# A change to a kernel

A Trainium2 kernel in Tile. Each change is traced through the code before it is run; then its result is given, and at the end why.

## The inputs

From the reference program:

~~~python
D_MODEL = 1024
BATCH = 1
SEQ = 256
DEPTH = 1
CHUNK = 64
CONV_CH = D_MODEL
CONV_K = 31
D_INNER = 2 * D_MODEL
HEAD_DIM = 64
N_HEADS = D_INNER // HEAD_DIM
N_GROUPS = 8
HEADS_PER_GROUP = N_HEADS // N_GROUPS
D_STATE = 128
SSM_CONV_K = 4
XBC_CH = D_INNER + 2 * N_GROUPS * D_STATE
FFN_HIDDEN = ((8 * D_MODEL // 3 + 255) // 256) * 256
RMS_EPS = 1e-6
LN_EPS = 1e-5
OFF_Z = 2 * CONV_CH
OFF_XBC = OFF_Z + D_INNER
OFF_DT = OFF_XBC + XBC_CH
OFF_GATE = OFF_DT + N_HEADS
IN_COLS = OFF_GATE + 2 * D_MODEL
LRU_HEADS = 16
LRU_HEAD_DIM = 64
D_LRU = LRU_HEADS * LRU_HEAD_DIM
SC_GROUPS = 8
SC_GROUP_DIM = 64
D_SC = SC_GROUPS * SC_GROUP_DIM
D_MIX = D_LRU + D_SC
D_IN = 2 * D_LRU + 3 * D_SC
LRU_CONV_WIDTH = 4
SC_CONV_WIDTH = 3
RG_C = 8.0
D_FF = 3 * D_MODEL
FFN_CONV_WIDTH = 3
EPS = 1e-6
_drawn_inputs = setup_inputs
def setup_inputs(seed=0):
    out = dict(first_inputs(seed))
    for name, value in second_inputs(seed + 1).items():
        if name != "x":
            out[name + "_2"] = value
    return out
def setup_inputs(seed=0):
    import zlib
    import numpy as np
    out = dict(_drawn_inputs(seed))
    spreads = {}
    factors = {'gate_b': 8.0,
     'glu_b': 4.783,
     'conv_ln_b': 5.726,
     'conv_pw_b': 3.452,
     'ssm_conv_b': 2.689,
     'norm1_g_2': 5.926,
     'lru_conv_b_2': 27.568,
     'lru_ba_2': 64.0,
     'lru_bx_2': 64.0,
     'norm2_g_2': 46.376,
     'final_g_2': 7.493}
    for name, (base, spread) in spreads.items():
        noise = np.random.default_rng([zlib.crc32(name.encode()), seed]).standard_normal(out[name].shape)
        drawn = base * np.exp(spread * noise) if base else spread * noise
        out[name] = jnp.asarray(drawn.astype(out[name].dtype))
    for name, factor in factors.items():
        out[name] = (out[name] * factor).astype(out[name].dtype)
    return out
~~~

## The kernel

This version passes the check below.

~~~python
from collections import deque
from contextlib import ExitStack, contextmanager
from functools import partial
import concourse.bass as bass
import concourse.tile as tile
from concourse import mybir
from concourse._compat import with_exitstack
F32 = mybir.dt.float32
F32R = mybir.dt.float32r
BF16 = mybir.dt.bfloat16
AF = mybir.ActivationFunctionType
ALU = mybir.AluOpType
PSUM = bass.MemoryType.PSUM
P = 128
T = 256
DM = 1024
FH = 2816
DFF = 3072
RMS_EPS = 1e-6
LN_EPS = 1e-5
OFF_Z, OFF_XBC, OFF_DT, OFF_GATE = 2048, 4096, 8192, 8224
AHEAD = 1
WARM = 8
DTLATE = 15.0
WHOLE = (0, 14, 38, 40)
ROUNDS = 1
VERBOSE = 0
MIX = 1.0
PIECE = 4
THIN = (56, 57, 58, 90, 91, 92, 110, 111, 112)
REST = 3.0
FINE = 1
UBUFS = 30
NPROD = (4, 4, 4, 4)
LATER = 200.0
RATE = 1.5
DELAY = 2
XLATE = 0.0
SOON = 20.0
TOL = 100.0
TABLE_US = 8.0
COLS = [
    ("mix_pre_g", 8), ("glu_b", 16), ("conv_dw_w", 31 * 8), ("conv_dw_b", 8),
    ("conv_ln_g", 8), ("conv_ln_b", 8), ("conv_pw_b", 8), ("ssm_conv_w", 4 * 32),
    ("ssm_conv_b", 32), ("gate_b", 16), ("d_skip", 16), ("ssm_norm_g", 16),
    ("dt_bias", 1), ("a_log", 1),
    ("lru_conv_w_2", 4 * 8), ("lru_conv_b_2", 8), ("lru_ba_2", 8), ("lru_bx_2", 8),
    ("lru_lambda_2", 8), ("sc_conv_w_2", 3 * 4), ("ffn_conv_w_2", 3 * 48),
]
COFF, _n = {}, 0
for _name, _w in COLS:
    COFF[_name] = _n
    _n += _w
NCOL = _n
K8 = [(0, 4), (4, 4)]
K12 = [(8, 4), (0, 4), (4, 4)]
K22 = [(0, 2)] + [(k, 4) for k in range(2, 22, 4)]
K24 = [(k, 4) for k in range(0, 24, 4)]
K_ID, K_LOW, K_MASK, K_E, K_SEL, K_N = 0, 128, 256, 384, 416, 432
def free_size(ap):
    n = 1
    for d in ap.shape[1:]:
        n *= d
    return n
def cost_ns(eng, method, args, kw):
    out = args[0]
    n = free_size(out)
    if eng == "pe":
        if method == "transpose":
            return 0.8333 * n
        lhs = args[1]
        if lhs.dtype == BF16:
            return 0.4167 * n
        if lhs.dtype == F32R:
            return (0.4167 if n >= 256 else 1.6667) * n
        return (1.6667 if free_size(lhs) > 64 else 0.9) * n
    if eng == "act":
        t = (51 if args[1].space == PSUM else 93) + 0.8333 * n
        t += 93 * sum(isinstance(kw.get(k), bass.AP) for k in ("bias", "scale"))
        return t + (92 if "accum_out" in kw else 0)
    if eng == "dve":
        if method == "scalar_tensor_tensor":
            return (129 if isinstance(args[2], bass.AP) else 67) + 1.042 * n
        if method == "tensor_scalar":
            return (129 if isinstance(args[2], bass.AP) else 67) + 0.52 * n
        if method in ("tensor_copy", "memset"):
            return 67 + 0.52 * n
        return 67 + (6.3 if method == "reciprocal" else 1.042) * n
    return 100 + 0.9 * n
class Op:
    __slots__ = ("i", "eng", "ns", "calls", "prio", "deps", "tiles", "func", "dma")
class Recorder:
    LATENCY = 130.0
    TABLES = {AF.Exp: 1, AF.Sigmoid: 2, AF.Silu: 3, AF.Gelu_apprx_tanh: 4, AF.Sqrt: 5}
    def __init__(self, nc):
        self.nc, self.ops, self.clock, self.offset, self.group = nc, [], 0.0, 0.0, None
        self.seen, self.open = {}, False
        self.tensors = {}
    def engine(self, key, eng):
        return Engine(self, key, eng)
    @contextmanager
    def shift(self, us):
        old, self.offset = self.offset, self.offset + us
        yield
        self.offset = old
    @contextmanager
    def block(self):
        self.open, self.group = True, None
        yield
        self.open, self.group = False, None
    def region(self, ap):
        t = ap.tensor
        row = 1
        for d in t.shape[1:]:
            row *= d
        if ap.space == PSUM:
            return (0, 128, 0, row)
        p, f = divmod(ap.offset, row)
        last = f + sum((n - 1) * s for s, n in ap.ap[1:])
        return (p, p + ap.ap[0][1], f, last + 1)
    def add(self, key, eng, method, args, kw):
        outs = [args[0]] + ([kw["accum_out"]] if "accum_out" in kw else [])
        ins = [x for x in (*args[1:], *(v for k, v in kw.items() if k != "accum_out")) if isinstance(x, bass.AP)]
        dma = method == "dma_start"
        ns = 60.0 if dma else cost_ns(key, method, args, kw)
        if self.open and self.group is not None:
            op = self.group
            op.ns += ns
        else:
            op = Op()
            op.i, op.eng, op.ns, op.calls, op.deps, op.tiles = len(self.ops), key, ns, [], set(), set()
            op.prio = self.clock + self.offset
            op.func = args[2] if key == "act" and not dma else None
            op.dma = 0
            self.ops.append(op)
            self.group = op
        if dma:
            op.dma = 4 * free_size(args[0]) * args[0].shape[0]
        op.calls.append((eng, method, args, kw))
        if key == "pe":
            self.clock += ns / 1000
        for aps, w in ((ins, False), (outs, True)):
            for ap in aps:
                t = ap.tensor
                if not hasattr(t, "tag_meta"):
                    continue
                self.tensors[t.name] = t
                op.tiles.add(t.name)
                r = self.region(ap)
                kept = []
                for o, q, ow in self.seen.setdefault(t.name, []):
                    hit = q[0] < r[1] and r[0] < q[1] and q[2] < r[3] and r[2] < q[3]
                    if hit and (w or ow) and o != op.i:
                        op.deps.add(o)
                    inside = r[0] <= q[0] and q[1] <= r[1] and r[2] <= q[2] and q[3] <= r[3]
                    if not (w and inside):
                        kept.append((o, q, ow))
                if (op.i, r, w) not in kept:
                    kept.append((op.i, r, w))
                self.seen[t.name] = kept
    def links(self):
        ops = self.ops
        self.succ = [[] for _ in ops]
        for o in ops:
            for d in o.deps:
                self.succ[d].append(o.i)
        self.uses, self.order, self.where = {}, {}, {}
        for o in ops:
            for t in sorted(o.tiles):
                if t not in self.uses:
                    self.where[t] = self.tensors[t].tag
                    self.order.setdefault(self.where[t], []).append(t)
                self.uses[t] = self.uses.get(t, 0) + 1
    def place(self, prio):
        ops, succ, where = self.ops, self.succ, self.where
        n = len(ops)
        users, order = dict(self.uses), {k: list(v) for k, v in self.order.items()}
        slots = {}
        for t, tag in where.items():
            slots.setdefault(tag, [(0.0, k, ()) for k in range(self.tensors[t].tag_meta.bufs)])
        wait = [len(o.deps) for o in ops]
        ready, end, start = [0.0] * n, [0.0] * n, [0.0] * n
        self.after = [[] for _ in ops]
        placed, mine_of, touched, number = set(), {}, {}, 1000
        free, able = {}, {}
        for o in ops:
            able.setdefault(o.eng, set())
            free[o.eng] = 0.0
            if not wait[o.i]:
                able[o.eng].add(o.i)
        table, dma_free = 0, 0.0
        out = []
        def slot_time(new):
            s = 0.0
            for tag in {where[t] for t in new}:
                mine = [t for t in new if where[t] == tag]
                earlier = min(order[tag].index(t) for t in mine)
                if len(slots[tag]) < earlier + len(mine):
                    return None
                s = max(s, sorted(slots[tag])[len(mine) - 1][0])
            return s
        while len(out) < n:
            best = None
            for e, ids in able.items():
                cand = []
                low = None
                for i in ids:
                    s = max(free[e], ready[i])
                    if best is not None and s > best[0] + TOL:
                        continue
                    if low is not None and s > low + TOL:
                        continue
                    new = [t for t in ops[i].tiles if t not in placed]
                    if new:
                        q = slot_time(new)
                        if q is None:
                            continue
                        s = max(s, q)
                    if low is None or s < low:
                        low = s
                    cand.append((s, i))
                pick = None
                for s, i in cand:
                    if s <= low + TOL:
                        p = prio[i]
                        if e == "act" and self.TABLES.get(ops[i].func, table) != table:
                            p += TABLE_US
                        if pick is None or (p, i) < pick[:2]:
                            pick = (p, i, s)
                if pick and (best is None or pick[2] < best[0]):
                    best = (pick[2], pick[1], e)
            if best is None:
                raise RuntimeError("no instruction can be placed")
            s, i, e = best
            o = ops[i]
            ns = o.ns
            if e == "act":
                f = self.TABLES.get(o.func)
                if f is not None and f != table:
                    table, ns = f, ns + 1283
                elif o.func == AF.Tanh and table in (0, 5):
                    table, ns = 1, ns + 1283
            start[i], free[e] = s, s + ns
            end[i] = s + ns
            if o.dma:
                dma_free = max(dma_free, s + 1500) + o.dma / 360
                end[i] = dma_free + 500
            able[e].discard(i)
            for t in o.tiles - placed:
                placed.add(t)
                tag = where[t]
                k = min(slots[tag])
                slots[tag].remove(k)
                order[tag].remove(t)
                for j in k[2]:
                    self.after[j].append(i)
            for t in o.tiles:
                users[t] -= 1
                touched.setdefault(t, []).append(i)
                if not users[t]:
                    number += 1
                    slots[where[t]].append((max(end[j] for j in touched[t]) + 50, number, tuple(touched[t])))
            for j in succ[i]:
                lat = 0.0 if ops[j].eng == e == "pe" else self.LATENCY
                ready[j] = max(ready[j], end[i] + lat)
                wait[j] -= 1
                if not wait[j]:
                    able[ops[j].eng].add(j)
            out.append(o)
        self.span, self.start, self.end_of = max(end), start, end
        return out
    def latest(self):
        ops, late, cursor = self.ops, {}, {}
        for o in sorted(ops, key=lambda o: (-self.end_of[o.i], -o.i)):
            t = cursor.get(o.eng, self.span)
            for j in self.succ[o.i]:
                t = min(t, late[j] - (0.0 if ops[j].eng == o.eng == "pe" else self.LATENCY))
            for j in self.after[o.i]:
                if j in late:
                    t = min(t, late[j] - 50)
            hold = self.end_of[o.i] - self.start[o.i]
            late[o.i] = t - hold
            cursor[o.eng] = t - (60.0 if o.dma else hold)
        return [late[o.i] / 1000 for o in ops]
    def schedule(self):
        self.links()
        prio = [o.prio for o in self.ops]
        best, out = None, None
        for k in range(ROUNDS):
            got = self.place(prio)
            if VERBOSE: print(k, self.span)
            if best is None or self.span < best:
                best, out, keep = self.span, got, (self.start, self.end_of)
            late = self.latest()
            prio = [MIX * l + (1 - MIX) * p for l, p in zip(late, prio)]
        self.span, (self.start, self.end_of) = best, keep
        return out
    def issue(self, call):
        eng, method, args, kw = call
        return getattr(eng, method)(*args, **kw)
    def run(self, tc):
        with tc.manual_schedule():
            for o in self.schedule():
                for call in o.calls:
                    self.issue(call)
class Engine:
    def __init__(self, rec, key, eng):
        self.rec, self.key, self.eng = rec, key, eng
    def __getattr__(self, method):
        return partial(self.put, method)
    def put(self, method, *args, **kw):
        self.rec.add(self.key, self.eng, method, args, kw)
@with_exitstack
def block_kernel(ctx: ExitStack, tc: tile.TileContext, a: dict, out: bass.AP):
    nc = tc.nc
    rec = Recorder(nc)
    act, dve, pe = rec.engine("act", nc.scalar), rec.engine("dve", nc.vector), rec.engine("pe", nc.tensor)
    sync, pool = rec.engine("sp", nc.sync), rec.engine("pool", nc.gpsimd)
    cp = ctx.enter_context(tc.tile_pool(name="cp", bufs=1))
    wp = ctx.enter_context(tc.tile_pool(name="wp", bufs=3))
    hp = ctx.enter_context(tc.tile_pool(name="hp", bufs=4))
    bp = ctx.enter_context(tc.tile_pool(name="bp", bufs=7))
    tp = ctx.enter_context(tc.tile_pool(name="tp", bufs=9))
    sp = ctx.enter_context(tc.tile_pool(name="sp", bufs=16))
    cvp = ctx.enter_context(tc.tile_pool(name="cvp", bufs=4))
    prp = ctx.enter_context(tc.tile_pool(name="prp", bufs=2))
    up = ctx.enter_context(tc.tile_pool(name="up", bufs=UBUFS))
    pa = ctx.enter_context(tc.tile_pool(name="pa", bufs=4, space=PSUM))
    pm = ctx.enter_context(tc.tile_pool(name="pm", bufs=4, space=PSUM))
    cnt = [0]
    def nm(s):
        cnt[0] += 1
        return f"{s}{cnt[0]}"
    def u(dt=F32, shape=(P, 2, T)):
        return up.tile(list(shape), dt, tag="u", name=nm("u"))
    def big(dt=F32, shape=(P, DM)):
        return bp.tile(list(shape), dt, tag="b", name=nm("b"))
    def row(dt=F32, shape=(64, T)):
        return tp.tile(list(shape), dt, tag="t", name=nm("t"))
    def small(n):
        return sp.tile([P, n], F32, tag="s", name=nm("s"))
    def acc():
        return pa.tile([P, 2, T], F32, tag="acc", name=nm("acc"))
    def misc(shape=(P, 2, T), dt=F32):
        return pm.tile(list(shape), dt, tag="m", name=nm("m"))
    def flat(t):
        return t.rearrange("p a b -> p (a b)")
    units = []
    def cols_unit(w, k0, nk, c0):
        units.append((nk, [(slice(0, 512), w[k0 * P:(k0 + nk) * P, c0:c0 + 512])]))
    def pair_unit(w, k0, nk, c0, c1):
        units.append((nk, [
            (slice(0, 256), w[k0 * P:(k0 + nk) * P, c0:c0 + 256]),
            (slice(256, 512), w[k0 * P:(k0 + nk) * P, c1:c1 + 256]),
        ]))
    w_in, w_in_2 = a["w_in"], a["w_in_2"]
    for g in range(4):
        for k in (0, 4):
            pair_unit(w_in, k, 4, 256 * g, 1024 + 256 * g)
    def w_in_group(c):
        for k in (0, 4):
            cols_unit(w_in, k, 4, c)
    for g in range(4):
        w_in_group(OFF_XBC + 2048 + 512 * g)
    for g in range(4):
        w_in_group(OFF_Z + 512 * g)
        w_in_group(OFF_XBC + 512 * g)
    for g in range(4):
        w_in_group(OFF_GATE + 512 * g)
    for g in range(2):
        for k in (0, 4, 8, 12):
            cols_unit(a["ssm_out_w"], k, 4, 512 * g)
    for g in range(2):
        for k in (0, 4):
            cols_unit(a["conv_pw_w"], k, 4, 512 * g)
    for k in (0, 4):
        for c in range(2):
            cols_unit(a["w_out"], k, 4, 512 * c)
    for g in range(11):
        for k in (0, 4):
            pair_unit(a["w_gate_up"], k, 4, 256 * g, FH + 256 * g)
    for k, n in K22:
        for c in range(2):
            cols_unit(a["w_down"], k, n, 512 * c)
    for c in (1024, 0, 512, 2560, 3072, 2048, 1536):
        for k in (0, 4):
            cols_unit(w_in_2, k, 4, c)
    for k, n in K12:
        for c in range(2):
            cols_unit(a["w_out_2"], k, n, 512 * c)
    for g in range(12):
        for k in (0, 4):
            pair_unit(a["w_up_2"], k, 4, 256 * g, DFF + 256 * g)
    for k, n in K24:
        for c in range(2):
            cols_unit(a["w_down_2"], k, n, 512 * c)
    wt = {}
    fine = set(THIN)
    issued, taken = [0], [0]
    def ahead(n):
        while issued[0] < min(n, len(units)):
            i = issued[0]
            nk, parts = units[i]
            raw = wp.tile([P, 4, 512], F32, tag="raw", name=f"raw{i}")
            if i in WHOLE:
                n = 2 if i == 0 else nk
                for k in range(0, nk, n):
                    for cs, src in parts:
                        sync.dma_start(raw[:, k:k + n, cs], src[k * P:(k + n) * P].rearrange("(k p) c -> p k c", p=P))
                wt[i] = (raw, None, nk)
                issued[0] += 1
                continue
            hi = wp.tile([P, 4, 512], F32R, tag="hi", name=f"hi{i}")
            lo = wp.tile([P, 4, 512], F32R, tag="lo", name=f"lo{i}")
            for cs, src in parts:
                sync.dma_start(raw[:, :nk, cs], src.rearrange("(k p) c -> p k c", p=P))
            n = PIECE if issued[0] not in fine else FINE
            for k in range(0, nk, n):
                ks = slice(k, min(k + n, nk))
                act.activation(hi[:, ks], raw[:, ks], AF.Copy)
                dve.tensor_tensor(lo[:, ks], raw[:, ks], hi[:, ks].bitcast(F32), ALU.subtract)
            wt[i] = (hi, lo, nk)
            issued[0] += 1
    def take():
        i = taken[0]
        taken[0] += 1
        ahead(i + 1 + AHEAD)
        return wt.pop(i)
    def fit(o, x):
        return o.rearrange("p (t n) -> p t n", t=2) if len(x.shape) == 3 else o
    def half(x, t):
        return x[:, t] if len(x.shape) == 3 else x[:, t * P:(t + 1) * P]
    steps, credit = deque(), [0.0]
    def hook():
        credit[0] += RATE
        while steps and credit[0] >= 1.0:
            steps.popleft()()
            credit[0] -= 1.0
        credit[0] = min(credit[0], RATE)
    def mm3(ps, lh, ll, rh, rl, start, stop):
        pe.matmul(ps, lh, rh, start=start, stop=False, skip_group_check=True)
        pe.matmul(ps, ll, rh, start=False, stop=False, skip_group_check=True)
        pe.matmul(ps, lh, rl, start=False, stop=stop, skip_group_check=True)
    def a_group(h, nu, hw=None):
        ps = (acc(), acc())
        for i in range(nu):
            hi, lo, nk = take()
            last = i == nu - 1
            if lo is None:
                for k in range(nk):
                    for b in range(2):
                        with rec.block():
                            for c in (2 * b, 2 * b + 1):
                                pe.matmul(ps[b][:, c % 2], hi[:, k, c * P:(c + 1) * P], hw[4 * i + k],
                                          start=i == 0 and k == 0 and c % 2 == 0, stop=last and k == nk - 1, skip_group_check=True)
                    hook()
                continue
            for c in range(4):
                cs = slice(c * P, (c + 1) * P)
                o = fit(ps[c // 2][:, c % 2], h[0][0])
                with rec.block():
                    for k in range(nk):
                        hh, hl = h[4 * i + k]
                        s0 = i == 0 and k == 0 and c % 2 == 0
                        pe.matmul(o, hi[:, k, cs], hh, start=s0, stop=False, skip_group_check=True)
                        pe.matmul(o, hi[:, k, cs], hl, start=False, stop=False, skip_group_check=True)
                with rec.block():
                    for k in range(nk):
                        pe.matmul(o, lo[:, k, cs], h[4 * i + k][0], start=False, stop=last and k == nk - 1, skip_group_check=True)
                hook()
        return ps
    def b_part(o, w, h, k0, t, first, last):
        hi, lo, nk = w
        with rec.block():
            for k in range(nk):
                hh, hl = h[k0 + k]
                pe.matmul(o, half(hh, t), hi[:, k], start=first and k == 0, stop=False, skip_group_check=True)
                pe.matmul(o, half(hl, t), hi[:, k], start=False, stop=False, skip_group_check=True)
        with rec.block():
            for k in range(nk):
                pe.matmul(o, half(h[k0 + k][0], t), lo[:, k], start=False, stop=last and k == nk - 1, skip_group_check=True)
    def b_pair(h):
        w = [take(), take()]
        ps = [flat(acc()) for _ in range(2)]
        for t in range(2):
            for i in range(2):
                b_part(ps[t], w[i], h, 4 * i, t, i == 0, i == 1)
        return ps
    def b_all(h, k_units, done):
        ps = [[flat(acc()) for _ in range(2)] for _ in range(2)]
        for i, (k0, _) in enumerate(k_units[:-1]):
            for c in range(2):
                w = take()
                for t in range(2):
                    b_part(ps[t][c], w, h, k0, t, i == 0, False)
        w = [take(), take()]
        warm = small(1)
        act.activation(warm, w[0][0][:, 0, 0:1].bitcast(F32), AF.Sqrt, scale=0.0)
        for t in range(2):
            for c in range(2):
                b_part(ps[t][c], w[c], h, k_units[-1][0], t, False, True)
            done(t, ps[t])
    def split(src):
        hi, lo = u(F32R), u(F32R)
        act.activation(hi, src, AF.Copy)
        dve.tensor_tensor(lo, src, hi.bitcast(F32), ALU.subtract)
        return [(hi[:, i], lo[:, i]) for i in range(2)]
    def new_h():
        hi, lo = [[hp.tile([P, 2, 4, P], F32R, tag="h", name=nm("h")) for _ in range(2)] for _ in range(2)]
        return hi, lo, [(hi[k // 4][:, :, k % 4], lo[k // 4][:, :, k % 4]) for k in range(8)]
    xt = [big(), big()]
    kc = cp.tile([P, K_N], F32, name="kc")
    pc = cp.tile([P, NCOL], F32, name="pc")
    sync.dma_start(kc[:, :P], a["consts"][:, :P])
    act.dma_start(xt[0], a["x"][:P, :])
    sync.dma_start(xt[1], a["x"][P:, :])
    act.dma_start(pc[:, :8], a["cols"][:, :8])
    ahead(1)
    sync.dma_start(kc[:, P:], a["consts"][:, P:])
    sync.dma_start(pc[:, 8:], a["cols"][:, 8:])
    def col(name, i, rows=P):
        return pc[:rows, COFF[name] + i:COFF[name] + i + 1]
    ident = kc[:, K_ID:K_ID + P]
    low = kc[:, K_LOW:K_LOW + P]
    ones = cp.tile([P, P], F32, name="ones")
    dve.memset(ones, 1.0)
    eps = cp.tile([P, 3], F32, name="eps")
    dve.memset(eps[:, 0:1], RMS_EPS)
    dve.memset(eps[:, 1:2], LN_EPS)
    dve.memset(eps[:, 2:3], 4.0 * RMS_EPS)
    idb = cp.tile([P, P], BF16, name="idb")
    mkb = cp.tile([P, 2, P], BF16, name="mkb")
    er = cp.tile([64, 32], F32R, name="er")
    def rstd_of(ss, n, scale, e=0):
        sd, rs = small(n), small(n)
        act.activation(sd, ss, AF.Sqrt, bias=eps[:, e:e + 1], scale=scale)
        dve.reciprocal(rs, sd)
        return rs
    def sum_sq(dst, src):
        junk = u(F32, (P, 512))
        act.activation(junk, src, AF.Square, accum_out=dst)
    def norm_col(parts, e=0):
        ss, s1 = small(2), small(1)
        for c in range(2):
            sum_sq(ss[:, c:c + 1], parts[c])
        dve.tensor_tensor(s1, ss[:, 0:1], ss[:, 1:2], ALU.add)
        return rstd_of(s1, 1, 1.0 / DM, e)
    def diag(rs):
        d = row(F32, (P, P))
        dve.tensor_scalar(d, ident, rs, None, ALU.mult)
        return d
    def put_t(src, hi, lo, c, t, dg=None):
        ps = misc((P, 4, P))
        for k in range(4):
            x = src[:, k * P:(k + 1) * P]
            if dg is None:
                pe.transpose(ps[:, k], x, ident)
            else:
                pe.matmul(ps[:, k], x, dg, start=True, stop=True, skip_group_check=True)
        act.activation(hi[c][:, t], ps, AF.Copy)
        dve.tensor_tensor(lo[c][:, t], ps, hi[c][:, t].bitcast(F32), ALU.subtract)
    def softplus(dst, v, mk):
        e, rc, z, z2, q, mx = mk(), mk(), mk(), mk(), mk(), mk()
        act.activation(e, v, AF.Abs)
        act.activation(e, e, AF.Exp, scale=-1.0)
        dve.tensor_scalar(rc, e, 2.0, None, ALU.add)
        dve.reciprocal(rc, rc)
        dve.tensor_tensor(z, e, rc, ALU.mult)
        dve.tensor_tensor(z2, z, z, ALU.mult)
        dve.tensor_scalar(q, z2, 1.0 / 15.0, None, ALU.mult)
        for c in (13.0, 11.0, 9.0, 7.0, 5.0, 3.0):
            dve.scalar_tensor_tensor(q, q, 1.0 / c, z2, ALU.add, ALU.mult)
        dve.scalar_tensor_tensor(q, q, 1.0, z, ALU.add, ALU.mult)
        dve.tensor_scalar(mx, v, 0.0, None, ALU.max)
        dve.scalar_tensor_tensor(dst, q, 2.0, mx, ALU.mult, ALU.add)
    def load_row(name):
        r = big()
        sync.dma_start(r, a[name].to_broadcast([P, DM]))
        return r
    act.activation(small(1), eps[:, 0:1], AF.Sqrt)
    ps = acc()
    for _ in range(WARM):
        pe.matmul(ps[:, 0, :P], ones, ones, start=True, stop=True)
    hw = [big(F32, (P, 4, T)) for _ in range(2)]
    hh, hl = [[hp.tile([P, 4, T], F32R, tag="h", name=nm("h")) for _ in range(2)] for _ in range(2)]
    xp = [misc() for _ in range(4)]
    ss, s1 = small(3), small(1)
    act.activation(big(), xt[0], AF.Square, accum_out=ss[:, 0:1])
    sum_sq(ss[:, 1:2], xt[1][:, :512])
    dve.scalar_tensor_tensor(u(F32, (P, 512)), xt[1][:, 512:], 1.0, xt[1][:, 512:], ALU.mult, ALU.mult, accum_out=ss[:, 2:3])
    for t in range(2):
        for k in range(8):
            pe.transpose(xp[k // 2][:, k % 2, t * P:(t + 1) * P], xt[t][:, k * P:(k + 1) * P], ident)
    rs = [rstd_of(ss[:, 0:1], 1, 1.0 / DM)]
    dve.tensor_tensor(s1, ss[:, 1:2], ss[:, 2:3], ALU.add)
    rs.append(rstd_of(s1, 1, 1.0 / DM))
    rb = acc()
    for t in range(2):
        pe.matmul(rb[:, 0, t * P:(t + 1) * P], rs[t].to_broadcast([P, P]), ident, start=True, stop=True, skip_group_check=True)
    for i in range(4):
        xg = u()
        for c in range(2):
            g = col("mix_pre_g", 2 * i + c)
            if c:
                dve.tensor_scalar(xg[:, c], xp[i][:, c], g, None, ALU.mult)
            else:
                act.activation(xg[:, c], xp[i][:, c], AF.Copy, scale=g)
        j, ks = i // 2, slice(2 * i % 4, 2 * i % 4 + 2)
        dve.tensor_tensor(hw[j][:, ks], xg, rb[:, 0].unsqueeze(1).to_broadcast([P, 2, T]), ALU.mult)
        act.activation(hh[j][:, ks], hw[j][:, ks], AF.Copy)
        dve.tensor_tensor(hl[j][:, ks], hw[j][:, ks], hh[j][:, ks].bitcast(F32), ALU.subtract)
    h = [(hh[k // 4][:, k % 4], hl[k // 4][:, k % 4]) for k in range(8)]
    hw = [hw[k // 4][:, k % 4] for k in range(8)]
    with rec.shift(DTLATE):
        dve.tensor_copy(idb, ident)
        for r in range(2):
            dve.tensor_copy(mkb[:, r], kc[:, K_MASK:K_MASK + P])
        act.activation(er, kc[:64, K_E:K_E + 32], AF.Copy)
        wd, wdh, wdl = big(F32, (P, 8, P)), big(F32R, (P, 8, P)), big(F32R, (P, 8, P))
        pool.memset(wd, 0.0)
        for r in range(2):
            sync.dma_start(wd[:, :, 32 * r:32 * r + 32], w_in[:, OFF_DT:OFF_DT + 32].rearrange("(k p) c -> p k c", p=P))
        act.activation(wdh, wd, AF.Copy)
        dve.tensor_tensor(wdl, wd, wdh.bitcast(F32), ALU.subtract)
        ps = misc()
        for k in range(8):
            mm3(fit(ps[:, 0], h[k][0]), wdh[:, k], wdl[:, k], h[k][0], h[k][1], k == 0, k == 7)
        dv, dt, adt, acs = row(), row(), row(), row()
        act.activation(dv, ps[:64, 0], AF.Identity, bias=col("dt_bias", 0, 64))
        softplus(dt, dv, row)
        an = small(1)
        act.activation(an[:64], col("a_log", 0, 64), AF.Exp)
        dve.tensor_scalar(adt, dt, an[:64], -1.0, ALU.mult, ALU.mult)
        for c in range(2):
            cs = slice(c * P, (c + 1) * P)
            dve.tensor_tensor_scan(acs[:, cs], ones[:64], adt[:, cs], 0.0, ALU.mult, ALU.add)
        ah = row(F32R)
        act.activation(ah, acs, AF.Copy)
        st = cp.tile([64, 3, P], F32R, name="st")
        for seg, c in ((0, 1), (1, 0), (2, 1)):
            cs = slice(c * P, (c + 1) * P)
            dve.tensor_copy(st[:32, seg], ah[:32, cs].bitcast(F32))
            dve.tensor_tensor(st[32:64, seg], acs[32:64, cs], ah[32:64, cs].bitcast(F32), ALU.subtract)
        ps = misc((P, 6, 32))
        for i, (src, c) in enumerate(((dt, 0), (dt, 1), (acs, 1), (acs, 0), (adt, 0))):
            pe.transpose(ps[:, i], src[:32, c * P:(c + 1) * P], ident[:32, :32])
        tok = cp.tile([P, 5, 32], F32, name="tok")
        dve.tensor_copy(tok, ps[:, :5])
        bias = cp.tile([P, 3, 32], F32, name="bias")
        dve.tensor_scalar(bias[:, 0:2], tok[:, 2:4], -1.0, None, ALU.mult)
        ps = misc((P, 1, 32))
        pe.matmul(ps[:, 0], low, tok[:, 4], start=True, stop=True)
        dve.tensor_copy(bias[:, 2], ps[:, 0])
    cv, v = [], []
    def tap(k, ct):
        y, x = cv[ct // 2][:, ct % 2], v[ct // 2][:, ct % 2]
        w = col("conv_dw_w", 31 * ct + k)
        if k == 30:
            act.activation(y, x, AF.Identity, scale=w, bias=col("conv_dw_b", ct))
        else:
            s = 30 - k
            dve.scalar_tensor_tensor(y[:, s:], x[:, :T - s], w, y[:, s:], ALU.mult, ALU.add)
    def tap2(k, i):
        s = 30 - k
        pr = prp.tile([P, 2, T], F32, tag="pr", name=nm("pr"))
        for c in range(2):
            act.activation(pr[:, c, s:], v[i][:, c, :T - s], AF.Copy, scale=col("conv_dw_w", 31 * (2 * i + c) + k))
        dve.tensor_tensor(cv[i][:, :, s:], cv[i][:, :, s:], pr[:, :, s:], ALU.add)
    def conv_taps(i):
        cv.append(cvp.tile([P, 2, T], F32, tag="cv", name=nm("cv")))
        for k in range(30, -1, -1):
            if k < 30 and (k * NPROD[i]) // 30 != ((k + 1) * NPROD[i]) // 30:
                tap2(k, i)
            else:
                tap(k, 2 * i)
                tap(k, 2 * i + 1)
    for g in range(4):
        pv, pg = a_group(h, 2, hw)
        sg, vt = u(), u()
        for c in range(2):
            act.activation(sg[:, c], pg[:, c], AF.Sigmoid, bias=col("glu_b", 8 + 2 * g + c))
        for c in range(2):
            dve.scalar_tensor_tensor(vt[:, c], pv[:, c], col("glu_b", 2 * g + c), sg[:, c], ALU.add, ALU.mult)
        v.append(vt)
        with rec.shift(LATER):
            conv_taps(g)
    xbc = {}
    def xbc_group(g):
        for b, ps in enumerate(a_group(h, 2, hw)):
            y = u()
            for c in range(2):
                ct = 4 * g + 2 * b + c
                w = [col("ssm_conv_w", 4 * ct + k) for k in range(4)]
                act.activation(y[:, c], ps[:, c], AF.Identity, scale=w[3], bias=col("ssm_conv_b", ct))
            for k in (2, 1, 0):
                for c in range(2):
                    s = 3 - k
                    dve.scalar_tensor_tensor(y[:, c, s:], ps[:, c, :T - s], col("ssm_conv_w", 4 * (4 * g + 2 * b + c) + k),
                                             y[:, c, s:], ALU.mult, ALU.add)
            o = u()
            with rec.shift(XLATE):
                act.activation(o, y, AF.Silu)
            xbc[2 * g + b] = o
    live = {}
    def ssd_prep(g):
        xs = xbc[g]
        bt, ct = xbc[8 + g // 2][:, g % 2], xbc[12 + g // 2][:, g % 2]
        pg = misc((P, 512))
        pe.matmul(pg[:, 0:128], bt[:, P:], ct[:, P:], start=True, stop=True, skip_group_check=True)
        pe.matmul(pg[:, 128:384], bt[:, :P], ct, start=True, stop=True, skip_group_check=True)
        gs = u(F32, (P, 512))
        act.activation(gs[:, :384], pg[:, :384], AF.Copy)
        px = misc()
        for c in range(2):
            for s in range(2):
                pe.transpose(px[:, s, c * P:(c + 1) * P], xs[:, c, s * P:(s + 1) * P], ident)
        xd = u()
        for s in range(2):
            for r in range(4):
                hs = slice(64 * r, 64 * r + 64)
                act.activation(xd[:, s, hs], px[:, s, hs], AF.Copy, scale=tok[:, s, 4 * g + r:4 * g + r + 1])
        live[g] = (gs, xd)
    def ssd_a(g, r):
        hd = 4 * g + r
        pd = misc((P, 512))
        pe.matmul(pd[:, :384], er[:, hd:hd + 1].to_broadcast([64, P]), flat(st), start=True, stop=False, skip_group_check=True)
        pe.matmul(pd[:, :256], idb, flat(mkb), start=False, stop=True, skip_group_check=True)
        d = u(F32, (P, 512))
        for i in range(3):
            ss = slice(i * P, (i + 1) * P)
            act.activation(d[:, ss], pd[:, ss], AF.Exp, bias=bias[:, i, hd:hd + 1])
        dve.tensor_tensor(d[:, :384], d[:, :384], live[g][0][:, :384], ALU.mult)
        live[g, r] = d
    def ssd_b(g, r):
        if r == 0:
            live[g, "y"] = misc()
        py, xd, m = live[g, "y"], live[g][1], live.pop((g, r))
        o = py[64 * (r % 2):64 * (r % 2) + 64, r // 2]
        hs = slice(64 * r, 64 * r + 64)
        pe.matmul(o, xd[:, 0, hs], m[:, 128:384], start=True, stop=False, skip_group_check=True)
        pe.matmul(o[:, P:], xd[:, 1, hs], m[:, 0:128], start=False, stop=True, skip_group_check=True)
    def ssd_end(g):
        xs, py = xbc[g], live.pop((g, "y"))
        live.pop(g)
        for c in range(2):
            dve.scalar_tensor_tensor(xs[:, c], xs[:, c], col("d_skip", 2 * g + c), py[:, c], ALU.mult, ALU.add)
        dve.tensor_tensor(xs, xs, zt[g], ALU.mult)
    def ssd_steps(g):
        a, b = [partial(ssd_a, g, r) for r in range(4)], [partial(ssd_b, g, r) for r in range(4)]
        return [partial(ssd_prep, g), a[0], a[1], b[0], a[2], b[1], a[3], b[2], b[3], partial(ssd_end, g)]
    hy = [None] * 16
    def ssd_norm(g0):
        ps = misc()
        for g in range(g0, g0 + 4):
            sq = u()
            act.activation(sq, xbc[g], AF.Square)
            for c in range(2):
                pe.matmul(ps[:4, 0], kc[:, K_SEL + 4 * (g - g0):K_SEL + 4 * (g - g0) + 4], sq[:, c],
                          start=g == g0 and c == 0, stop=g == g0 + 3 and c == 1)
        sd, rs = row(F32, (4, T)), row(F32, (4, T))
        act.activation(sd, ps[:4, 0], AF.Sqrt, bias=eps[:4, 0:1], scale=1.0 / 256)
        dve.reciprocal(rs, sd)
        live["rs", g0] = rs
    def ssd_scale(g):
        pb = misc()
        pe.matmul(pb[:, 0], ident[:4, g % 4:g % 4 + 1].to_broadcast([4, P]), live["rs", g // 4 * 4], start=True, stop=True)
        for c in range(2):
            dve.scalar_tensor_tensor(xbc[g][:, c], xbc[g][:, c], col("ssm_norm_g", 2 * g + c), pb[:, 0], ALU.mult, ALU.mult)
        hy[2 * g:2 * g + 2] = split(xbc[g])
    gt = []
    half_b = small(16)
    dve.tensor_scalar(half_b, pc[:, COFF["gate_b"]:COFF["gate_b"] + 16], 0.5, None, ALU.mult)
    def gate_group(g):
        for b, ps in enumerate(a_group(h, 2, hw)):
            o = u()
            for c in range(2):
                act.activation(o[:, c], ps[:, c], AF.Tanh, scale=0.5, bias=half_b[:, 4 * g + 2 * b + c:4 * g + 2 * b + c + 1])
            if g < 2:
                act.activation(o, o, AF.Identity, bias=ones[:, 0:1])
            gt.append(o)
    zt = []
    def z_group(g):
        for ps in a_group(h, 2, hw):
            z = u()
            act.activation(z, ps, AF.Silu)
            zt.append(z)
    for g in range(4, 8):
        xbc_group(g)
    for g in range(4):
        z_group(g)
        xbc_group(g)
        steps.extend([lambda: None] * DELAY + ssd_steps(2 * g) + ssd_steps(2 * g + 1))
        if g % 2 == 1:
            steps.append(partial(ssd_norm, 2 * g - 2))
            steps.extend(partial(ssd_scale, i) for i in range(2 * g - 2, 2 * g + 2))
    for g in range(4):
        gate_group(g)
    while steps:
        steps.popleft()()
    ps = misc()
    for ct in range(8):
        pe.matmul(ps[:, 0], ones, cv[ct // 2][:, ct % 2], start=ct == 0, stop=ct == 7)
    mu = row(F32, (P, T))
    act.activation(mu, ps[:, 0], AF.Copy, scale=1.0 / DM)
    ps = misc()
    for i in range(4):
        dve.tensor_tensor(cv[i], cv[i], mu.unsqueeze(1).to_broadcast([P, 2, T]), ALU.subtract)
        sq = u()
        act.activation(sq, cv[i], AF.Square)
        for c in range(2):
            pe.matmul(ps[:, 0], ones, sq[:, c], start=i == 0 and c == 0, stop=i == 3 and c == 1)
    sd, rs = row(F32, (P, T)), row(F32, (P, T))
    act.activation(sd, ps[:, 0], AF.Sqrt, bias=eps[:, 1:2], scale=1.0 / DM)
    dve.reciprocal(rs, sd)
    hc = []
    for i in range(4):
        dve.tensor_tensor(cv[i], cv[i], rs.unsqueeze(1).to_broadcast([P, 2, T]), ALU.mult)
        for c in range(2):
            act.activation(cv[i][:, c], cv[i][:, c], AF.Silu, scale=col("conv_ln_g", 2 * i + c), bias=col("conv_ln_b", 2 * i + c))
        hc.extend(split(cv[i]))
    for g in range(2):
        for b, ps in enumerate(a_group(hy, 4, [xbc[k // 2][:, k % 2] for k in range(16)])):
            o = gt[4 + 2 * g + b]
            dve.scalar_tensor_tensor(o, o, 1.0, ps, ALU.add, ALU.mult)
    hm = []
    for g in range(2):
        for b, ps in enumerate(a_group(hc, 2, [cv[k // 2][:, k % 2] for k in range(8)])):
            i = 2 * g + b
            o = gt[i]
            for c in range(2):
                dve.scalar_tensor_tensor(o[:, c], ps[:, c], col("conv_pw_b", 2 * i + c), o[:, c], ALU.add, ALU.mult)
            dve.tensor_tensor(o, o, gt[4 + i], ALU.add)
            hm.extend(split(o))
    def load_rows(*names):
        return [load_row(n) for n in names]
    def mixed_in(post, pre, x, e=0):
        pg, g = load_rows(post, pre)
        xg = [big(), big()]
        for t in range(2):
            dve.tensor_tensor(xg[t], x[t], g, ALU.mult)
        dve.tensor_tensor(g, pg, g, ALU.mult)
        hi, lo, h = new_h()
        rn = [None, None]
        def done(t, ps):
            with rec.shift(-SOON):
                rs = norm_col(ps, e)
                for c in range(2):
                    cs = slice(512 * c, 512 * c + 512)
                    y = u(F32, (P, 512))
                    dve.scalar_tensor_tensor(y, ps[c], rs, g[:, cs], ALU.mult, ALU.mult)
                    dve.tensor_tensor(xg[t][:, cs], xg[t][:, cs], y, ALU.add)
                    put_t(xg[t][:, cs], hi, lo, c, t)
            with rec.shift(REST):
                for c in range(2):
                    cs = slice(512 * c, 512 * c + 512)
                    y = u(F32, (P, 512))
                    dve.scalar_tensor_tensor(y, ps[c], rs, pg[:, cs], ALU.mult, ALU.mult)
                    dve.tensor_tensor(x[t][:, cs], x[t][:, cs], y, ALU.add)
                rn[t] = norm_col([x[t][:, :512], x[t][:, 512:]])
        return done, h, rn
    done, h, rn = mixed_in("mix_post_g", "ffn_pre_g", xt, 2)
    b_all(hm, K8, done)
    f = []
    for g in range(11):
        ps = b_pair(h)
        sg = u()
        for t in range(2):
            act.activation(sg[:, t], ps[t][:, :T], AF.Silu, scale=rn[t])
            dve.scalar_tensor_tensor(sg[:, t], ps[t][:, T:], rn[t], sg[:, t], ALU.mult, ALU.mult)
        pf = misc()
        for c in range(2):
            for t in range(2):
                pe.transpose(pf[:, c, t * P:(t + 1) * P], sg[:, t, c * P:(c + 1) * P], ident)
        f.extend(split(pf))
    c8, lam = small(8), small(8)
    dve.tensor_scalar(lam, pc[:, COFF["lru_lambda_2"]:COFF["lru_lambda_2"] + 8], -1.0, None, ALU.mult)
    softplus(c8, lam, lambda: small(8))
    dve.tensor_scalar(c8, c8, -8.0, None, ALU.mult)
    done, h, rn = mixed_in("ffn_post_g", "norm1_g_2", xt)
    b_all(f, K22, done)
    bd = []
    for w in range(2):
        for i in range(2):
            t_ = u(F32, (P, 4, P))
            sync.dma_start(t_, a["lru_w"][w, 4 * i:4 * i + 4].rearrange("k p c -> p k c"))
            bd.append(t_)
    def gate_half():
        ps = b_pair(h)
        o = [u(F32, (P, 512)) for _ in range(2)]
        for t in range(2):
            act.activation(o[t], ps[t], AF.Gelu_apprx_tanh, scale=rn[t])
        return o
    gg = [gate_half()]
    rb = row(F32, (P, T))
    ps = misc()
    for t in range(2):
        pe.matmul(ps[:, 0, t * P:(t + 1) * P], ones, diag(rn[t]), start=True, stop=True, skip_group_check=True)
    dve.tensor_copy(rb, ps[:, 0])
    rb2 = row(F32, (P, T))
    dve.tensor_tensor(rb2, rb, rb, ALU.mult)
    def both(r):
        return r.unsqueeze(1).to_broadcast([P, 2, T])
    xl = []
    for g in range(2):
        for b, ps in enumerate(a_group(h, 2)):
            z, y = u(), u()
            dve.tensor_tensor(z, ps, both(rb), ALU.mult)
            for c in range(2):
                ct = 4 * g + 2 * b + c
                act.activation(y[:, c], z[:, c], AF.Identity, scale=col("lru_conv_w_2", 4 * ct + 3), bias=col("lru_conv_b_2", ct))
            for k in (2, 1, 0):
                for c in range(2):
                    s = 3 - k
                    dve.scalar_tensor_tensor(y[:, c, s:], z[:, c, :T - s], col("lru_conv_w_2", 4 * (4 * g + 2 * b + c) + k),
                                             y[:, c, s:], ALU.mult, ALU.add)
            xl.append(y)
    la, ea, hx = [None] * 4, [None] * 4, []
    def lru_gates(i):
        pr, pi = misc(), misc()
        for c in range(2):
            ct = 2 * i + c
            pe.matmul(pr[:, c], bd[ct // 4][:, ct % 4], xl[i][:, c], start=True, stop=True, skip_group_check=True)
            pe.matmul(pi[:, c], bd[2 + ct // 4][:, ct % 4], xl[i][:, c], start=True, stop=True, skip_group_check=True)
        r, ig = u(), u()
        for c in range(2):
            act.activation(r[:, c], pr[:, c], AF.Sigmoid, bias=col("lru_ba_2", 2 * i + c))
            act.activation(ig[:, c], pi[:, c], AF.Sigmoid, bias=col("lru_bx_2", 2 * i + c))
        dve.tensor_tensor(xl[i], xl[i], ig, ALU.mult)
        dve.tensor_tensor(r, r, c8[:, 2 * i:2 * i + 2].unsqueeze(2).to_broadcast([P, 2, T]), ALU.mult)
        la[i] = r
    def lru_decay(i):
        e, a2 = u(), u()
        act.activation(e, la[i], AF.Exp)
        act.activation(la[i], la[i], AF.Tanh)
        act.activation(a2, e, AF.Square)
        dve.scalar_tensor_tensor(la[i], a2, 1.0, la[i], ALU.add, ALU.mult)
        ea[i] = e
    def lru_input(i):
        act.activation(la[i], la[i], AF.Sqrt, scale=-1.0)
        dve.tensor_tensor(xl[i], xl[i], la[i], ALU.mult)
        for c in range(2):
            dve.tensor_tensor_scan(la[i][:, c], ea[i][:, c], xl[i][:, c], 0.0, ALU.mult, ALU.add)
    def lru_out(i):
        pg = misc()
        for c in range(2):
            k = (2 * i + c) % 4
            for t in range(2):
                pe.transpose(pg[:, c, t * P:(t + 1) * P], gg[i // 2][t][:, k * P:(k + 1) * P], ident)
        dve.tensor_tensor(la[i], la[i], pg, ALU.mult)
        hx.extend(split(la[i]))
    for i in range(4):
        steps.append(partial(lru_gates, i))
    for i in range(4):
        steps.append(partial(lru_decay, i))
    for i in range(4):
        steps.append(partial(lru_input, i))
    cc = []
    for ps in a_group(h, 2):
        o = u()
        dve.tensor_tensor(o, ps, both(rb2), ALU.mult)
        cc.append(o)
    cy = []
    for b, ps in enumerate(a_group(h, 2)):
        dve.tensor_tensor(cc[b], ps, cc[b], ALU.mult)
        y = u()
        for c in range(2):
            ct = 2 * b + c
            act.activation(y[:, c], cc[b][:, c], AF.Identity, scale=col("sc_conv_w_2", 3 * ct + 2))
            for k in (1, 0):
                s = 2 - k
                dve.scalar_tensor_tensor(y[:, c, s:], cc[b][:, c, :T - s], col("sc_conv_w_2", 3 * ct + k), y[:, c, s:], ALU.mult, ALU.add)
        cy.append(y)
    hs = []
    for b, ps in enumerate(a_group(h, 2)):
        dve.tensor_tensor(cy[b], ps, cy[b], ALU.mult)
        dve.tensor_tensor(cy[b], cy[b], both(rb), ALU.mult)
        hs.extend(split(cy[b]))
    gg.append(gate_half())
    while steps:
        steps.popleft()()
    for i in range(4):
        lru_out(i)
    hx = hx + hs
    hi, lo, h = new_h()
    gr, = load_rows("norm2_g_2")
    def done2(t, ps):
        with rec.shift(-SOON):
            xg = big()
            for c in range(2):
                cs = slice(512 * c, 512 * c + 512)
                dve.tensor_tensor(xt[t][:, cs], ps[c], xt[t][:, cs], ALU.add)
            rs = norm_col([xt[t][:, :512], xt[t][:, 512:]])
            for c in range(2):
                cs = slice(512 * c, 512 * c + 512)
                dve.tensor_tensor(xg[:, cs], xt[t][:, cs], gr[:, cs], ALU.mult)
            d = diag(rs)
            for c in range(2):
                put_t(xg[:, 512 * c:512 * c + 512], hi, lo, c, t, d)
    b_all(hx, K12, done2)
    f = []
    for g in range(12):
        if g == 0:
            ps, pt = b_pair(h), [misc(), misc()]
            for t in range(2):
                y = u(F32, (P, 512))
                act.activation(y, ps[t], AF.Copy)
                for b in range(2):
                    for c in range(2):
                        pe.transpose(pt[b][:, c, t * P:(t + 1) * P], y[:, (2 * b + c) * P:(2 * b + c + 1) * P], ident)
            ps = pt
        else:
            ps = a_group(h, 2)
        ys = []
        for b in range(2):
            y = u()
            for c in range(2):
                act.activation(y[:, c], ps[b][:, c], AF.Identity, scale=col("ffn_conv_w_2", 3 * (24 * b + 2 * g + c) + 2))
            for k in (1, 0):
                for c in range(2):
                    s = 2 - k
                    dve.scalar_tensor_tensor(y[:, c, s:], ps[b][:, c, :T - s], col("ffn_conv_w_2", 3 * (24 * b + 2 * g + c) + k),
                                             y[:, c, s:], ALU.mult, ALU.add)
            ys.append(y)
        act.activation(ys[0], ys[0], AF.Gelu_apprx_tanh)
        dve.tensor_tensor(ys[0], ys[0], ys[1], ALU.mult)
        f.extend(split(ys[0]))
    gr, = load_rows("final_g_2")
    def done3(t, ps):
        y = big()
        with rec.shift(-SOON):
            for c in range(2):
                cs = slice(512 * c, 512 * c + 512)
                dve.tensor_tensor(xt[t][:, cs], ps[c], xt[t][:, cs], ALU.add)
            rs = norm_col([xt[t][:, :512], xt[t][:, 512:]])
            for c in range(2):
                cs = slice(512 * c, 512 * c + 512)
                dve.tensor_tensor(y[:, cs], xt[t][:, cs], gr[:, cs], ALU.mult)
            act.activation(y[:, :512], y[:, :512], AF.Copy, scale=rs)
            act.dma_start(out[t * P:(t + 1) * P, :512], y[:, :512])
            dve.tensor_scalar(y[:, 512:], y[:, 512:], rs, None, ALU.mult)
            sync.dma_start(out[t * P:(t + 1) * P, 512:], y[:, 512:])
    b_all(f, K24, done3)
    rec.run(tc)
_BIG = ["w_in", "conv_pw_w", "ssm_out_w", "w_out", "w_gate_up", "w_down", "w_in_2", "w_out_2", "w_up_2", "w_down_2"]
_ROWS = ["mix_post_g", "ffn_pre_g", "ffn_post_g", "norm1_g_2", "norm2_g_2", "final_g_2"]
_TAPS = {"conv_dw_w": 31, "ssm_conv_w": 4, "lru_conv_w_2": 4, "sc_conv_w_2": 3, "ffn_conv_w_2": 3}
def kernel(**inputs):
    import numpy as _np
    import concourse.bacc as _bacc
    import concourse.tile as _tile
    from concourse import mybir as _mybir
    from concourse.bass_utils import run_bass_kernel_spmd as _run
    ins = {k: _np.asarray(v) for k, v in inputs.items()}
    arrays = {"x": ins["x"].reshape(T, DM)}
    for n in _BIG:
        arrays[n] = ins[n][0]
    for n in _ROWS:
        arrays[n] = ins[n].reshape(1, DM)
    cols = _np.zeros((P, NCOL), _np.float32)
    for n, w in COLS:
        v = ins[n].reshape(ins[n].shape[1:])
        o = COFF[n]
        if n in _TAPS:
            k = _TAPS[n]
            cols[:, o:o + w] = v.reshape(k, w // k, P).transpose(2, 1, 0).reshape(P, w)
        elif n in ("dt_bias", "a_log"):
            cols[:32, o] = v
            cols[32:64, o] = v
        elif n == "d_skip":
            cols[:, o:o + w] = _np.repeat(v, 64).reshape(w, P).T
        else:
            cols[:, o:o + w] = v.reshape(w, P).T
    arrays["cols"] = cols
    lru = _np.zeros((2, 8, P, P), _np.float32)
    for i, n in enumerate(("lru_wa_2", "lru_wx_2")):
        w = ins[n][0]
        for b in range(8):
            lru[i, b, :64, :64] = w[2 * b]
            lru[i, b, 64:, 64:] = w[2 * b + 1]
    arrays["lru_w"] = lru
    i = _np.arange(P)
    k = _np.zeros((P, K_N), _np.float32)
    k[:, K_ID:K_ID + P] = i[:, None] == i[None, :]
    k[:, K_LOW:K_LOW + P] = i[:, None] > i[None, :]
    k[:, K_MASK:K_MASK + P] = _np.where(i[:, None] > i[None, :], -1e30, 0.0)
    k[:, K_E:K_E + 32] = (i[:, None] % 32) == _np.arange(32)[None, :]
    for g in range(4):
        k[:, K_SEL + 5 * g] = 1.0
    arrays["consts"] = k
    nc = _bacc.Bacc("TRN2", target_bir_lowering=False, num_devices=1)
    aps, feed = {}, {}
    for n, v in arrays.items():
        v = _np.ascontiguousarray(v)
        feed[f"in_{n}"] = v
        aps[n] = nc.dram_tensor(f"in_{n}", v.shape, _mybir.dt.from_np(v.dtype), kind="ExternalInput").ap()
    o = nc.dram_tensor("out_0", (T, DM), F32, kind="ExternalOutput").ap()
    with _tile.TileContext(nc) as tc:
        block_kernel(tc, aps, o)
    r = _run(nc, [feed], core_ids=[0])
    return r.results[0]["out_0"].reshape(1, T, DM)
~~~

## The check

Each version is built for the chip and then run in the instruction-level simulator with its race detector on. The run must end, and the outputs must be finite and agree with the reference within bounds. A version can fail by a data race, a semaphore race, a deadlock, NaN or inf, wrong values, a read of memory that it has not written, or a refusal by the build. The simulator fills memory that was never written with NaN and refuses most reads of bytes that still belong to an earlier tile. Tile gives a tile its slot at its first write; tiles of one tag take their slots in the order in which the code first writes them, while other ready work may be reordered; a deadlock over slots is found when the kernel is built.

## Change 1, to the kernel above

~~~diff
--- before.py
+++ after.py
@@ -114,10 +114,25 @@
         for d in t.shape[1:]:
             row *= d
         if ap.space == PSUM:
-            return (0, 128, 0, row)
+            return (0, 128, ((0, row),))
         p, f = divmod(ap.offset, row)
-        last = f + sum((n - 1) * s for s, n in ap.ap[1:])
-        return (p, p + ap.ap[0][1], f, last + 1)
+        dims, starts = list(ap.ap[1:]), [f]
+        while dims and len(starts) * dims[0][0] <= 16:
+            n, s = dims.pop(0)
+            starts = [x + i * s for x in starts for i in range(n)]
+        size, out = 1 + sum((n - 1) * s for n, s in dims), []
+        for x in sorted(starts):
+            if out and x <= out[-1][1]:
+                out[-1] = (out[-1][0], max(out[-1][1], x + size))
+            else:
+                out.append((x, x + size))
+        return (p, p + ap.ap[0][1], tuple(out))
+    @staticmethod
+    def hit(a, b):
+        return a[0] < b[1] and b[0] < a[1] and any(x < v and u < y for x, y in a[2] for u, v in b[2])
+    @staticmethod
+    def inside(a, b):
+        return b[0] <= a[0] and a[1] <= b[1] and all(any(u <= x and y <= v for u, v in b[2]) for x, y in a[2])
     def add(self, key, eng, method, args, kw):
         outs = [args[0]] + ([kw["accum_out"]] if "accum_out" in kw else [])
         ins = [x for x in (*args[1:], *(v for k, v in kw.items() if k != "accum_out")) if isinstance(x, bass.AP)]
@@ -149,11 +164,9 @@
                 r = self.region(ap)
                 kept = []
                 for o, q, ow in self.seen.setdefault(t.name, []):
-                    hit = q[0] < r[1] and r[0] < q[1] and q[2] < r[3] and r[2] < q[3]
-                    if hit and (w or ow) and o != op.i:
+                    if (w or ow) and o != op.i and self.hit(q, r):
                         op.deps.add(o)
-                    inside = r[0] <= q[0] and q[1] <= r[1] and r[2] <= q[2] and q[3] <= r[3]
-                    if not (w and inside):
+                    if not (w and self.inside(q, r)):
                         kept.append((o, q, ow))
                 if (op.i, r, w) not in kept:
                     kept.append((op.i, r, w))
~~~

### Trace

1. The diff, hunk by hunk.
- Hunk 1a: the PSUM branch of `region` returns `(0, 128, ((0, row),))` in place of `(0, 128, 0, row)`. It touches every `acc` and `m` tile.
- Hunk 1b: for SBUF, `last` is replaced by a list of intervals built from `dims`, `starts` and `size`. It touches every SBUF tile that has `tag_meta`.
- Hunk 1c: new static methods `hit` and `inside`.
- Hunk 2: `add` calls them to fill `op.deps` and prune `self.seen`.
- No engine instruction, shape, pool or semaphore is edited. Only `deps`, and through them the order in which `run` issues calls, can change.

2. PSUM branch. `hit` on two such regions gives `0 < row and 0 < row`, true. `inside` gives `0 <= 0 and row <= row`, true. This equals the old result, so PSUM dependences are unchanged.

3. Pair order in `ap.ap`. An access pattern is a list of [step, count] pairs. The passing code agrees: `for s, n in ap.ap[1:]`, and `ap.ap[0][1]` as the partition count, which the new code keeps. The new code reads `dims[0][0]` as a count, unpacks `n, s = dims.pop(0)` and sums `(n - 1) * s for n, s in dims`. So `n` receives the step and `s` the count. Does the swap shrink the regions?

4. A contiguous 2-D operand, `xt[0]`, shape [128, 1024]: `dims = [[1, 1024]]`. The test `1 * 1 <= 16` holds, the pop gives `n = 1, s = 1024`, `starts = [f]`, `dims` is empty and `size = 1`. The region is `(f, f + 1)`, a single element.

5. A full `u()` tile, unmerged: `dims = [[256, 2], [1, 256]]`. `256 <= 16` fails and nothing is popped. `size = 1 + 255*2 + 0*256 = 511`, region [0, 511), nearly right by accident. If the dims are merged to `[[1, 512]]` the region is [0, 1). Which form the builder holds is not printed.

6. A broadcast, `rs[t].to_broadcast([P, P])`: `dims = [[0, 128]]`. `0 <= 16` holds, `n = 0`, `range(0)` is empty, so `starts = []` and the region has no intervals. `hit` is then always false. The matmul `pe.matmul(rb[:, 0, ...], rs[t].to_broadcast([P, P]), ident, ...)` loses its edge from `dve.reciprocal(rs, sd)`. No exception arises: `sorted([])` is empty, the loop does not run, and `tuple(out)` yields an empty tuple.

7. Consequence of a lost edge. `run` issues calls in the order from `place`, and Tile derives its dependences from the order in which calls are traced. A reader issued before its writer is thus, for Tile, a read that comes first; its semaphores are consistent with that order, so no race between these two is created, but the read finds bytes that its writer has not yet written. `place` takes any op with `wait == 0` whose new tiles have a slot, and `slot_time` does not distinguish a read from a write.

8. Column reads of `pc`. The write `act.dma_start(pc[:, :8], ...)` has region [0, 1); `sync.dma_start(pc[:, 8:], ...)` has [8, 9). `col(name, i)` is one element, either `[[1, 1]]` or no dim, region [c, c+1). Only columns 0 and 8 keep their edge. `col("a_log", 0, 64)` sits at 8+16+248+8+8+8+8+128+32+16+16+16 = 512 for `dt_bias`, so 513. `act.activation(an[:64], col("a_log", 0, 64), AF.Exp)` therefore has no dependence and is ready at time 0. Likewise `dve.tensor_scalar(half_b, pc[:, COFF["gate_b"]:...], ...)` with region [464, 465), and `lam`.

9. Reads of `kc`. `kc[:, :P]` writes [0, 1), `kc[:, P:]` writes [128, 129). `ident` and `low` start at 0 and 128 and keep their edges. `kc[:, K_MASK:K_MASK + P]` starts at 256 and `kc[:64, K_E:K_E + 32]` at 384: the copies into `mkb` and `er` are free at time 0.

10. Reads of `xt`. `xt[t][:, k * P:(k + 1) * P]` has region [128k, 128k+1). For k = 0 it hits the load's [0, 1); for k = 1 (128) through k = 7 (896) it does not. These transposes stay chained by the PSUM regions and by `ident`: k = 1 follows k = 0 on `xp[0]`, but k = 2, 4, 6 for t = 0 wait only on the `kc` load. `dve.scalar_tensor_tensor(u(...), xt[1][:, 512:], ...)` has region [512, 513), writes a fresh tile and a column of `ss` that no other op writes, and has no dependence at all.

11. The start of `place`, by hand. `able` is ordered by first appearance: sp, act, dve, pe, pool. An engine's pick replaces `best` only for a strictly earlier start.
- Trip 1: all at 0, sp wins; op 0, the `kc[:, :P]` load; `free[sp] = 60`.
- Trip 2: sp offers 60, act offers 0 with lowest priority and index, the `xt[0]` load; `free[act] = 60`.
- Trip 3: dve at 0, `memset(ones)`, 67 + 0.52*128, about 134 ns.
- Pool at 0 may take `memset(wd)` if `slot_time` allows; harmless. PE has nothing ready this early except ops with lost edges and a free slot.
- At 60: sp issues the `xt[1]` load, act the `pc[:, :8]` load.
- At 120: sp issues the first `raw0` load, then at 180, 240, 300 the other three (two k steps, two parts, priority 0, lower index). `kc[:, P:]` goes at 360 and `pc[:, 8:]` at 420.
- At 120 act needs a pick. The Sqrt on `eps[:, 0:1]` waits for a memset that ends near 201 plus 130 latency and is not yet in `able`. The Square ops wait on loads ending after 2000 ns. What remains ready are the ops of steps 8 and 9.

12. Can those be placed at 120? The `er` copy reads `kc` (already placed) and writes `er`, its own tag in `cp` with one slot; `earlier = 0`, so `slot_time` returns 0. Its priority is clock plus `DTLATE`; the `an` Exp has a later clock and adds `TABLE_US`. So `act.activation(er, kc[:64, K_E:K_E + 32], AF.Copy)`, or another op with a lost edge, is issued at 120, ahead of the `kc[:, P:]` load at 360. Columns 384 to 415 of `kc` have no writer at that point in the trace. At 120 + about 120 ns act is free again before 420, and the `an` Exp (tag `s`, 16 slots, index below 16) reads `pc` column 513 before its load.

13. Other places. On dve, after the three `eps` memsets (about 337 ns) the `xt[1][:, 512:]` op comes after its load in issue order, so Tile orders it. The `mkb` copies follow later, likely after 360. Later losses repeat the pattern: `y[:, c, s:]` starts at 256c + s and misses the write at 256c; `wd[:, :, 32r:...]` overestimates and is safe. Tiles of rotating tags can be read before their first write, where the bytes belong to an earlier tile or the tile has no slot yet.

14. Weighing. The early read of `kc` and `pc` follows from the deterministic list scheduler, so it is certain. Possible earlier stops are at build time: "no instruction can be placed", a slot deadlock, or a builder check on a tile read before its write; the printed lines do not establish these. At run time the first bad access is the read of unwritten `kc` bytes into `er`. This may show as NaN through `er` and `an`, but reads of bytes not yet owned by the tile are expected to be refused before any output forms. The forecast is a read of unwritten or foreign memory.

Verdict before the run: it reads memory that it has not written, or goes out of bounds (chance of passing: 2 in 100).

### Result

The version read memory that it had not written, or went out of bounds.

~~~text
RuntimeError: Attempt to read data for sbuf tensor kc_90 (id: 8) accessed memory that's uninitialized
~~~

## Why change 1 failed

Another version passed the same check. Against the failing version:

~~~diff
--- before.py
+++ after.py
@@ -116,7 +116,7 @@
         if ap.space == PSUM:
             return (0, 128, ((0, row),))
         p, f = divmod(ap.offset, row)
-        dims, starts = list(ap.ap[1:]), [f]
+        dims, starts = [(n, s) for s, n in ap.ap[1:]], [f]
         while dims and len(starts) * dims[0][0] <= 16:
             n, s = dims.pop(0)
             starts = [x + i * s for x in starts for i in range(n)]
~~~

An access pattern holds [step, count] pairs, as the passing `for s, n in ap.ap[1:]` shows. The new `region` takes `list(ap.ap[1:])` and unpacks `n, s = dims.pop(0)`, so step and count are swapped. The deciding rule comes from the code: `run` issues calls in the order from `place`, and only `op.deps` keeps a reader behind its writer.

`sync.dma_start(kc[:, P:], ...)` has the pair [1, 304] and shrinks to [128, 129). The read `kc[:64, K_E:K_E + 32]` shrinks to [384, 385), so `hit` is false and the edge is lost. By hand count (not run), `place` puts the `er` copy on act at 120 and that load on sp at 300. Columns 384 to 415 are therefore read before any write. The message names only `kc_90`; this copy is likely the reader. In the passing kernel `last` gave [128, 432) and [384, 416), which overlap.

The repair `[(n, s) for s, n in ap.ap[1:]]` restores those intervals, and the one-element region for broadcasts. It is a cure, not a silencing, and also removes the broadcast and `y[:, c, s:]` losses.

A chip would be harmed too (not run): `er` would hold stale SBUF bytes, which `ssd_a` feeds into its decay matmul.

The trace in hindsight. The forecast was right. Steps 3, 9 and 12 decided it.
- Step 11, "`kc[:, P:]` goes at 360 and `pc[:, 8:]` at 420": the `raw0` regions [0, 1023), [256, 1279), [1024, 2047), [1280, 2303) overlap in a chain, so the last three of those loads wait. The step also missed that `ahead` reassigns `n` (to 2, then to `PIECE`), so `ahead(1)` records units 0 to 3. The first loads of `raw1` and `raw2` go at 180 and 240, `raw3` has no slot, and the two times are 300 and 360. Step 12 repeats the wrong times 360 and 420.
- Step 12, "Exp ... reads `pc` column 513 before its load": act, free at 239.7, picks the `eps` Sqrt (ready 331, priority 8), which holds act for a table load of 1283 ns, so the load at 360 goes before the Exp.
- Step 14, early read of "`pc`" "certain": only `kc`.

Steps 5 and 7 rested on unprinted builder behaviour. The result settles that the build accepts the order and that the read is refused before NaN appears.

To carry over. When a change rewrites how a hand-written scheduler computes regions from `ap.ap`, check the [step, count] order against the old code. Then compute the intervals for a wide contiguous write, an offset read inside it and a broadcast, to confirm that each reader still depends on its writer.
